# Transformer layer with differential and stick-breaking attention and product-key experts

A Trainium2 kernel in raw Bass, and a series of changes to it. Each change is traced through the code, then its result is given.

The kernel runs in stages, each a block with one program per engine and semaphores between them: constants, input projection, key and value preparation, decode attention, and a tile loop that joins prefill attention, merge and experts. The projection streams 512-column weight chunks through two `wbuf` slots, accumulates in six PSUM banks, and copies results through three `pout` slots to `proj_d`. The last block walks eight full tiles and one 64-row tile, and the experts of tile t - 1 run in the step of tile t. There the sync engine loads tiles and weights, GpSimd gathers expert rows, TensorE sums into banks 0 and 1, and ScalarE copies those sums into `y_sb`. VectorE then normalises `y_sb` in place and the sync engine stores it, with `s_yc`, `s_y_out` and `s_yst` ordering these uses.

## The inputs

The reference program's inputs, by name, type and shape:

~~~text
x_prompt: float32 [1, 1024, 1024]
x_sample: float32 [8, 8, 1024]
cache_k_diff: float32 [1, 20, 128, 4, 128]
cache_v_diff: float32 [1, 20, 128, 4, 128]
cache_k_sb: float32 [1, 20, 128, 8, 64]
cache_v_sb: float32 [1, 20, 128, 8, 64]
page_table: int32 [8, 2]
rel_bias: float32 [32, 4]
norm_mix: float32 [1, 1024]
w_in: float32 [1, 1024, 5120]
lambda_q1: float32 [1, 64]
lambda_k1: float32 [1, 64]
lambda_q2: float32 [1, 64]
lambda_k2: float32 [1, 64]
subln_gain: float32 [1, 128]
w_proj_diff: float32 [1, 512, 1024]
w_proj_sb: float32 [1, 512, 1024]
w_out: float32 [1, 1024, 1024]
norm_ffn: float32 [1, 1024]
peer_w_query: float32 [1, 1024, 1024]
peer_sub_keys: float32 [1, 8, 2, 128, 64]
peer_u: float32 [1, 16384, 1024]
peer_v: float32 [1, 16384, 1024]
norm_final: float32 [1024]
~~~

## The kernel

This version passes the check below. Parts that the changes do not touch are left out, as marked.

~~~python
from contextlib import ExitStack
import numpy as np
import concourse.bass as bass
from concourse import mybir
F32 = mybir.dt.float32
U32 = mybir.dt.uint32
I32 = mybir.dt.int32
ALU = mybir.AluOpType
ACT = mybir.ActivationFunctionType
AX = mybir.AxisListType.X
ds = bass.ds
P = 128
D = 1024
KD = D // P
NPT = 8
NS = 64
SEQ = NPT * P
T = SEQ + NS
W_IN = 5120
CH = 512
NCH = W_IN // CH
HA = 4
HB = 8
NB_DEC = 8
TD = 8
SLABW = 2 * SEQ - P
PAGES = 2
PAST = PAGES * P
KS = PAST + TD
PH = 8
TK = 16
NSLOT = PH * TK
R = 8
NDG = 4
BUCKETS = 32
MAXD = 128
EPS = 1e-6
QA, KA, VA, QB, KB, VB, GA, GB = 0, 512, 1024, 1536, 2048, 2560, 3072, 4096
NEG = -1e30
LOWEST = -3.0e38
LAM_INIT = 0.2
RELW = 2 * SEQ
# ... lines 43 to 59 left out
def build(nc, a, o):
    ctx = ExitStack()
    nc.disable_value_cache = True
    def dram(name, shape):
        return nc.dram_tensor(name, shape, F32, kind="Internal").ap()
    def semaphore(name):
        return ctx.enter_context(nc.semaphore(name))
# ... lines 67 to 75 left out
    with ctx:
        ps = ctx.enter_context(nc.psum_tensor("ps", [P, 8, CH], F32))
        def both(b):
            return ps[:, b:b + 2, :].rearrange("p b c -> p (b c)")
        def keep(name, shape, dt=F32):
            return ctx.enter_context(nc.sbuf_tensor(name, shape, dt))
# ... lines 82 to 91 left out
        with ExitStack() as stage:
            def sb(name, shape, dt=F32):
                return stage.enter_context(nc.sbuf_tensor(name, shape, dt))
# ... lines 95 to 103 left out
            s_mask = semaphore("c_mask")
            s_gain = semaphore("c_gain")
            s_lam = semaphore("c_lam")
            s_subk = semaphore("c_subk")
            s_tab = semaphore("c_tab")
            s_ident = semaphore("c_ident")
            s_zero = semaphore("c_zero")
            s_dot = semaphore("c_dot")
            s_exp = semaphore("c_exp")
            s_link = semaphore("c_link")
            s_dist = semaphore("c_dist")
            s_dcopy = semaphore("c_dcopy")
            s_skT = semaphore("c_skT")
            s_skc = semaphore("c_skc")
            s_store = semaphore("c_store")
            with nc.Block() as block:
                @block.sync
                def _(sp):
                    sp.dma_start(table[:], a["mask_rows"]).then_inc(s_mask, 16)
                    sp.dma_start(hot[:], a["distance_onehot"]).then_inc(s_tab, 16)
                    sp.wait_ge(s_mask, 16)
                    sp.dma_start(table[0:BUCKETS, 0:HA], a["rel_bias"], allow_slow_non_contiguous=True).then_inc(s_tab, 16)
                    sp.dma_start(subk[:], a["peer_sub_keys"][0].rearrange("h c n e -> n h c e")).then_inc(s_subk, 16)
                    for n, name in enumerate(("lambda_q1", "lambda_k1", "lambda_q2", "lambda_k2")):
                        sp.dma_start(lams[:, n, :], a[name][0:1, :].broadcast_to([P, 64])).then_inc(s_lam, 16)
                    sp.dma_start(gain_mix[:], a["norm_mix"][0:1, :].broadcast_to([P, D])).then_inc(s_gain, 16)
                    sp.dma_start(gain_ffn[:], a["norm_ffn"][0:1, :].broadcast_to([P, D])).then_inc(s_gain, 16)
                    sp.dma_start(gain_fin[:], a["norm_final"].rearrange("(o d) -> o d", o=1).broadcast_to([P, D])).then_inc(s_gain, 16)
                    sp.dma_start(gain_sub[:], a["subln_gain"][0:1, :].broadcast_to([P, P])).then_inc(s_gain, 16)
                    sp.wait_ge(s_dcopy, 4)
                    sp.dma_start(dist_d[:, :], dist[:]).then_inc(s_store, 16)
                    sp.wait_ge(s_store, 16)
                    sp.wait_ge(s_gain, 64)
                @block.gpsimd
                def _(pool):
                    pool.memset(ident[:], 0.0).then_inc(s_zero, 1)
                    pool.memset(subkT[:], 0.0).then_inc(s_zero, 1)
                    pool.memset(eps_t[:], EPS).then_inc(s_zero, 1)
                    pool.memset(one_t[:], 1.0).then_inc(s_zero, 1)
                    pool.iota(iota16[:], pattern=[[1, TK]], base=0, channel_multiplier=0,
                              allow_small_or_imprecise_dtypes=True).then_inc(s_zero, 1)
                    pool.wait_ge(s_zero, 1)
                    pool.affine_select(out=ident[:], in_=ident[:], compare_op=ALU.not_equal, fill=1.0,
                                       base=0, pattern=[[-1, P]], channel_multiplier=1).then_inc(s_ident, 1)
                @block.tensor
                def _(pe):
                    pe.wait_ge(s_tab, 32)
                    for c in range(4):
                        nc.tensor.matmul(ps[0:HA + 1, c, :], table[:], hot[:, c * CH:(c + 1) * CH],
                                         start=True, stop=True).then_inc(s_dist, 1)
                    pe.wait_ge(s_ident, 1)
                    pe.wait_ge(s_subk, 16)
                    for h in range(PH):
                        nc.tensor.transpose(ps[:, 4 + h // 4, (h % 4) * P:(h % 4 + 1) * P],
                                            subk[:, h].rearrange("n c e -> n (c e)"), ident[:]).then_inc(s_skT, 1)
                @block.vector
                def _(dve):
                    for c in range(4):
                        dve.wait_ge(s_dist, c + 1)
                        nc.vector.tensor_copy(dist[:, c * CH:(c + 1) * CH], ps[0:HA + 1, c, :]).then_inc(s_dcopy, 1)
                    dve.wait_ge(s_lam, 64)
                    for n in range(2):
                        nc.vector.tensor_tensor_reduce(out=prod[:, n, :], in0=lams[:, 2 * n, :], in1=lams[:, 2 * n + 1, :],
                                                       scale=1.0, scalar=0.0, op0=ALU.mult, op1=ALU.add,
                                                       accum_out=dots[:, n:n + 1]).then_inc(s_dot, 1)
                    dve.wait_ge(s_exp, 1)
                    nc.vector.tensor_tensor(diff[:], expd[:, 1:2], expd[:, 0:1], ALU.subtract).then_inc(s_link, 1)
                    dve.wait_ge(s_link, 1)
                    nc.vector.tensor_scalar_add(neg_lam[:], diff[:], -LAM_INIT).then_inc(s_link, 1)
                    dve.wait_ge(s_gain, 64)
                    nc.vector.tensor_scalar_mul(gain_sub[:], gain_sub[:], 1.0 - LAM_INIT).then_inc(s_link, 1)
                    dve.wait_ge(s_skT, PH)
                    dve.wait_ge(s_zero, 2)
                    for half in range(2):
                        rows = slice(64 * half, 64 * half + 64)
                        nc.vector.tensor_copy(subkT[rows, :, half * P:(half + 1) * P],
                                              both(4)[rows, :].rearrange("p (h n) -> p h n", n=P)).then_inc(s_skc, 1)
                @block.scalar
                def _(act):
                    act.wait_ge(s_dot, 2)
                    nc.scalar.activation(expd[:], dots[:], ACT.Exp).then_inc(s_exp, 1)
        with ExitStack() as stage:
            def sb(name, shape, dt=F32):
                return stage.enter_context(nc.sbuf_tensor(name, shape, dt))
# ... lines 188 to 194 left out
            rstd = sb("rstd", [P, 2])
            pout = sb("pout", [P, 3, CH])
            s_x = [semaphore(f"p_x{n}") for n in range(2)]
            s_w = [semaphore(f"p_w{n}") for n in range(2)]
            s_sum = semaphore("p_sum")
            s_rms = semaphore("p_rms")
            s_rstd = semaphore("p_rstd")
            s_xn = semaphore("p_xn")
            s_xT = semaphore("p_xT")
            s_xTc = semaphore("p_xTc")
            s_mm = semaphore("p_mm")
            s_ev = semaphore("p_ev")
            s_st = [semaphore(f"p_st{n}") for n in range(3)]
            s_turn_pool = semaphore("p_turn_pool")
            s_turn_act = semaphore("p_turn_act")
            tiles = [(t, P) for t in range(NPT)] + [(NPT, NS)]
            NT = len(tiles)
            with nc.Block() as block:
                def load_x(sp, t):
                    src = x_all[0][t * P:(t + 1) * P, :] if t < NPT else x_all[1]
                    sp.dma_start(xin[0:tiles[t][1], t % 2, :], src).then_inc(s_x[t % 2], 16)
                @block.sync
                def _(sp):
                    load_x(sp, 0)
                    load_x(sp, 1)
                    for n in range(2):
                        sp.dma_start(wbuf[:, n], w_in[:, :, n * CH:(n + 1) * CH]).then_inc(s_w[n], 16)
                    for t in range(2, NT):
                        sp.wait_ge(s_xn, t - 1)
                        load_x(sp, t)
                    with sp.Fori(0, NCH // 2 - 1) as i:
                        for n in range(2):
                            src = sp.snap(i * (2 * CH) + (2 + n) * CH)
                            sp.wait_ge(s_mm, i * (2 * NT) + (n + 1) * NT)
                            sp.dma_start(wbuf[:, n], w_in[:, :, ds(src, CH)]).then_inc(s_w[n], 16)
                @block.gpsimd
                def _(pool):
                    with pool.Fori(0, NCH // 2) as i:
                        for c in range(2):
                            for t, rows in tiles:
                                k = c * NT + t
                                col = pool.snap(i * (2 * CH) + c * CH)
                                pool.wait_ge(s_ev, i * (2 * NT) + k + 1)
                                pool.sem_inc(s_turn_pool, 1)
                                pool.dma_start(proj_d[t * P:t * P + rows, ds(col, CH)],
                                               pout[0:rows, k % 3, :]).then_inc(s_st[k % 3], 16)
                    for n in range(3):
                        pool.wait_ge(s_st[n], 16 * NCH * NT // 3)
                @block.vector
                def _(dve):
                    for t, rows in tiles:
                        b = t % 2
                        dve.wait_ge(s_x[b], 16 * (t // 2 + 1))
                        if t:
                            dve.wait_ge(s_sum, t)
                        nc.vector.tensor_tensor_reduce(out=sq[0:rows, :], in0=xin[0:rows, b, :], in1=xin[0:rows, b, :],
                                                       scale=1.0, scalar=0.0, op0=ALU.mult, op1=ALU.add,
                                                       accum_out=ssum[0:rows, b:b + 1]).then_inc(s_sum, 1)
                        dve.wait_ge(s_rms, t + 1)
                        nc.vector.reciprocal(rstd[0:rows, b:b + 1], rms[0:rows, b:b + 1]).then_inc(s_rstd, 1)
                        dve.wait_ge(s_rstd, t + 1)
                        if t >= 2:
                            dve.wait_ge(s_xT, 2 * (t - 1))
                        nc.vector.scalar_tensor_tensor(out=xn[0:rows, b, :], in0=xin[0:rows, b, :],
                                                       scalar=rstd[0:rows, b:b + 1], in1=gain_mix[0:rows, :],
                                                       op0=ALU.mult, op1=ALU.mult).then_inc(s_xn, 1)
                @block.scalar
                def _(act):
                    for t, rows in tiles:
                        b = t % 2
                        act.wait_ge(s_sum, t + 1)
                        nc.scalar.activation(rms[0:rows, b:b + 1], ssum[0:rows, b:b + 1], ACT.Sqrt,
                                             bias=eps_t[0:rows, :], scale=1.0 / D).then_inc(s_rms, 1)
                        for g in range(2):
                            act.wait_ge(s_xT, 2 * t + g + 1)
                            nc.scalar.copy(xnT[:, 4 * g:4 * g + 4, t * P:t * P + rows],
                                           ps[:, g, :].rearrange("p (k r) -> p k r", r=P)[:, :, 0:rows]).then_inc(s_xTc, 1)
                    with act.Fori(0, NCH // 2) as i:
                        for c in range(2):
                            for t, rows in tiles:
                                k = c * NT + t
                                act.wait_ge(s_mm, i * (2 * NT) + k + 1)
                                act.sem_inc(s_turn_act, 1)
                                act.wait_ge(s_st[k % 3], i * (16 * 2 * NT // 3) + 16 * (k // 3))
                                nc.scalar.copy(pout[0:rows, k % 3, :], ps[0:rows, k % 6 + 2, :]).then_inc(s_ev, 1)
                @block.tensor
                def _(pe):
                    for t, rows in tiles:
                        pe.wait_ge(s_xn, t + 1)
                        for g in range(2):
                            if t:
# ... lines 286 to 290 left out
                            m.then_inc(s_xT, 1)
                    pe.wait_ge(s_xTc, 2 * NT)
                    def chunk(c, i, after):
                        pe.wait_ge(s_w[c], i * 16 + 16)
                        for t, rows in tiles:
                            k = c * NT + t
                            if after is not None:
                                pe.wait_ge(s_ev, after + k - 5)
                            elif k >= 6:
                                pe.wait_ge(s_ev, k - 5)
                            for kt in range(KD):
                                m = nc.tensor.matmul(ps[0:rows, k % 6 + 2, :], xnT[:, kt, t * P:t * P + rows],
                                                     wbuf[:, c, kt, :], start=(kt == 0), stop=(kt == KD - 1))
                            m.then_inc(s_mm, 1)
                    for c in range(2):
                        chunk(c, 0, None)
                    with pe.Fori(1, NCH // 2) as i:
                        for c in range(2):
                            chunk(c, i, i * (2 * NT))
        keyT = keep("keyT", [P, KD, SEQ])
        val = keep("val", [P, NPT, D])
        with ExitStack() as stage:
            kst = stage.enter_context(nc.sbuf_tensor("kst", [P, 2, D], F32))
            flip = stage.enter_context(nc.sbuf_tensor("flip", [P, P], F32))
            climb = stage.enter_context(nc.sbuf_tensor("climb", [P, HA + 1, SLABW], F32))
            slab = stage.enter_context(nc.sbuf_tensor("slab", [P, HA + 1, SLABW], F32))
            QW = SLABW // 4
            s_climb = semaphore("k_climb")
            s_flip = semaphore("k_flip")
            s_mm = semaphore("k_mm")
            s_slab = semaphore("k_slab")
            s_slab_out = semaphore("k_slab_out")
            s_v = semaphore("k_v")
            s_k = [semaphore(f"k_k{n}") for n in range(2)]
            s_kT = semaphore("k_kT")
            s_kTc = semaphore("k_kTc")
            s_out = semaphore("k_out")
            with nc.Block() as block:
                @block.sync
                def _(sp):
                    for r in range(HA + 1):
                        sp.dma_start(climb[:, r, :], bass.AP(tensor=dist_d.tensor, offset=r * RELW,
                                                             ap=[[1, P], [1, SLABW]])).then_inc(s_climb, 16)
                    for t in range(NPT):
                        b = t % 2
                        if t >= 2:
                            sp.wait_ge(s_kT, 2 * (t - 1))
                        for n, col in enumerate((KA, KB)):
                            sp.dma_start(kst[:, b, n * CH:(n + 1) * CH],
                                         proj_d[t * P:(t + 1) * P, col:col + CH]).then_inc(s_k[b], 16)
                    sp.wait_ge(s_slab, 4 * (HA + 1))
                    sp.dma_start(slab_d.rearrange("r p c -> p r c"), slab[:]).then_inc(s_slab_out, 16)
                    sp.wait_ge(s_slab_out, 16)
                @block.gpsimd
                def _(pool):
                    pool.memset(flip[:], 0.0).then_inc(s_flip, 1)
                    pool.wait_ge(s_flip, 1)
                    pool.affine_select(out=flip[:], in_=flip[:], compare_op=ALU.not_equal, fill=1.0,
                                       base=1 - P, pattern=[[1, P]], channel_multiplier=1).then_inc(s_flip, 1)
                    for n, col in enumerate((VA, VB)):
                        pool.dma_start(val[:, :, n * CH:(n + 1) * CH],
                                       proj_d[0:SEQ, col:col + CH].rearrange("(t p) c -> p t c", p=P)).then_inc(s_v, 16)
                    for group, (r0, r1) in zip(kv_out, ((0, SEQ), (SEQ, T))):
                        for dst, col in zip(group, (KA, VA, KB, VB)):
                            pool.dma_start(dst, proj_d[r0:r1, col:col + CH]).then_inc(s_out, 16)
                    pool.wait_ge(s_v, 32)
                    pool.wait_ge(s_out, 16 * 8)
                @block.tensor
                def _(pe):
                    for t in range(NPT):
                        pe.wait_ge(s_k[t % 2], 32 * (t // 2 + 1))
                        for g in range(2):
                            if t:
                                pe.wait_ge(s_kTc, 2 * (t - 1) + g + 1)
                            for k in range(4):
                                u = 4 * g + k
                                m = nc.tensor.transpose(ps[:, g, k * P:(k + 1) * P],
                                                        kst[:, t % 2, u * P:(u + 1) * P], ident[:])
                            m.then_inc(s_kT, 1)
                    pe.wait_ge(s_flip, 2)
                    pe.wait_ge(s_climb, 16 * (HA + 1))
                    for n in range(4 * (HA + 1)):
                        if n >= 4:
                            pe.wait_ge(s_slab, n - 3)
                        c = (n % 4) * QW
                        nc.tensor.matmul(ps[:, 2 + n % 4, 0:QW], flip[:], climb[:, n // 4, c:c + QW],
                                         start=True, stop=True).then_inc(s_mm, 1)
                @block.vector
                def _(dve):
                    for n in range(4 * (HA + 1)):
                        dve.wait_ge(s_mm, n + 1)
                        c = (n % 4) * QW
                        nc.vector.tensor_copy(slab[:, n // 4, c:c + QW], ps[:, 2 + n % 4, 0:QW]).then_inc(s_slab, 1)
                @block.scalar
                def _(act):
                    for t in range(NPT):
                        for g in range(2):
                            act.wait_ge(s_kT, 2 * t + g + 1)
                            nc.scalar.copy(keyT[:, 4 * g:4 * g + 4, t * P:(t + 1) * P],
                                           ps[:, g, :].rearrange("p (u r) -> p u r", r=P)).then_inc(s_kTc, 1)
        with ExitStack() as stage:
            def sb(name, shape, dt=F32):
                return stage.enter_context(nc.sbuf_tensor(name, shape, dt))
# ... lines 394 to 414 left out
            s_qk = semaphore("s_qk")
            s_pt = semaphore("s_pt")
            s_add = semaphore("s_add")
            s_page = semaphore("s_page")
            s_val = [semaphore(f"s_val{n}") for n in range(2)]
            s_z = semaphore("s_z")
            s_qT = semaphore("s_qT")
            s_qTc = semaphore("s_qTc")
            s_blk = semaphore("s_blk")
            s_kT = semaphore("s_kT")
            s_kTc = semaphore("s_kTc")
            s_S = semaphore("s_S")
            s_sa = semaphore("s_sa")
            s_act = semaphore("s_act")
            s_dve = semaphore("s_dve")
            s_prob = semaphore("s_prob")
            s_T = semaphore("s_T")
            s_Tc = semaphore("s_Tc")
            s_pd = semaphore("s_pd")
            s_O = semaphore("s_O")
            s_Oc = semaphore("s_Oc")
            s_store = semaphore("s_store")
            s_link2 = semaphore("s_pTnew")
            A, B = slice(0, HA * 2 * TD), slice(HA * 2 * TD, P)
            KC = (P, P, TD)
# ... lines 440 to 442 left out
            with nc.Block() as block:
# ... lines 444 to 471 left out
                def _(pool):
                    pool.memset(qblk[:], 0.0).then_inc(s_z, 1)
                    for b in range(NB_DEC):
                        rows = slice(b * TD, (b + 1) * TD)
                        pool.wait_ge(s_Oc, 2 * b + 2)
                        for h in range(HA):
                            pool.dma_start(attn_d[rows, h * P:(h + 1) * P],
                                           oa[h * TD:(h + 1) * TD, h * P:(h + 1) * P]).then_inc(s_store, 16)
                        for h in range(HB):
                            pool.dma_start(attn_d[rows, CH + h * 64:CH + (h + 1) * 64],
                                           ob[h * TD:(h + 1) * TD, h * 64:(h + 1) * 64]).then_inc(s_store, 16)
                    pool.wait_ge(s_store, 16 * NB_DEC * (HA + HB))
# ... lines 484 to 533 left out
                def _(act):
# ... lines 535 to 537 left out
                    act.wait_ge(s_qT, 2)
                    nc.scalar.copy(knT[:], ps[:, 1, :].rearrange("p (u r) -> p u r", r=NS)).then_inc(s_qTc, 1)
                    act.wait_ge(s_qTc, 2)
                    def take_keys(b):
                        if b:
                            act.wait_ge(s_S, b)
                        for g in range(PAGES):
                            for j in range(2):
                                act.wait_ge(s_kT, 4 * b + 2 * g + j + 1)
                                nc.scalar.copy(kT[:, 4 * j:4 * j + 4, g * P:(g + 1) * P],
                                               ps[:, 2 * g + j, :].rearrange("p (u r) -> p u r", r=P)).then_inc(s_kTc, 1)
                        nc.scalar.copy(kT[:, :, PAST:KS], knT[:, :, b * TD:(b + 1) * TD]).then_inc(s_kTc, 1)
                    take_keys(0)
                    for b in range(NB_DEC):
# ... lines 552 to 563 left out
                        act.wait_ge(s_T, b + 1)
                        nc.scalar.copy(pT[:, 0:2, :], ps[:, 5, 0:2 * P].rearrange("p (c r) -> p c r", r=P)).then_inc(s_Tc, 0 + 1)
                @block.vector
                def _(dve):
# ... lines 568 to 611 left out
        with ExitStack() as stage:
            def sb(name, shape, dt=F32):
                return stage.enter_context(nc.sbuf_tensor(name, shape, dt))
# ... lines 615 to 665 left out
            s_qin = semaphore("a_qin")
            s_bias = [semaphore(f"a_bias{n}") for n in range(2)]
            s_bmask = semaphore("a_bmask")
            s_S = [semaphore(f"a_S{n}") for n in range(2)]
            s_Sr = [semaphore(f"a_Sr{n}") for n in range(2)]
            s_nm = semaphore("a_nm")
            s_exp = semaphore("a_exp")
            s_softc = semaphore("a_softc")
            s_soft = semaphore("a_soft")
            s_w = semaphore("a_w")
            s_pA = semaphore("a_pA")
            s_pB = semaphore("a_pB")
            s_T = semaphore("t_full")
            s_Tc = semaphore("t_taken")
            s_PV = semaphore("a_PV")
            s_Oc = semaphore("a_Oc")
            s_oin = semaphore("m_oin")
            s_adve = semaphore("a_dve")
            s_gin = semaphore("m_gin")
            s_xin = semaphore("m_xin")
            s_wr = [semaphore(f"m_wr{n}") for n in range(4)]
            s_wu = semaphore("m_wu")
            s_sig = semaphore("m_sig")
            s_ssh = semaphore("m_ssh")
            s_rmsh = semaphore("m_rmsh")
            s_mdve = semaphore("m_dve")
            s_On = semaphore("m_On")
            s_m = semaphore("m_m")
            s_h = semaphore("m_h")
            s_ssx = semaphore("r_ssx")
            s_rmsx = semaphore("r_rmsx")
            s_rdve = semaphore("r_dve")
            s_xn = semaphore("r_xn")
            s_qc = semaphore("r_qc")
            s_sc = semaphore("r_sc")
            s_scr = semaphore("r_scr")
            s_route = semaphore("r_route")
            s_shift = semaphore("r_shift")
            s_gexp = semaphore("r_gexp")
            s_idx = semaphore("r_idx")
            s_ring = [semaphore(f"e_ring{n}") for n in range(R)]
            s_dot = semaphore("e_dot")
            s_sum = semaphore("e_sum")
            s_idxv = semaphore("e_idxv")
            s_gelu = semaphore("e_gelu")
            s_wgt = semaphore("e_wgt")
            s_diag = semaphore("e_diag")
            s_res = semaphore("e_res")
            s_yc = semaphore("f_yc")
            s_ssy = semaphore("f_ssy")
            s_rmsy = semaphore("f_rmsy")
            s_fdve = semaphore("f_dve")
            s_y_out = semaphore("f_y")
            s_yst = semaphore("f_yst")
            turn = {n: semaphore(f"turn_{n}") for n in ("sync", "pool", "act", "dve")}
            NTB = 34
            NW = 24
# ... lines 723 to 733 left out
            def tile(t):
                return slice(t * P, t * P + P) if isinstance(t, int) else ds(t * P, P)
            def rows_of(t):
                return NS if isinstance(t, int) and t == NPT else P
            def window(row, t, kw):
                first = SLABW - SEQ - t * P
                return slab_d[row, :, first:first + kw] if isinstance(t, int) else slab_d[row, :, ds(first, kw)]
            def sync_attend(sp, t, kw):
                rows = tile(t)
                if not (isinstance(t, int) and t == 0):
                    sp.wait_ge(s_T, (t - 1) * NTB + (28))
                    sp.sem_inc(turn["sync"], 1)
                for n, col in enumerate((QA, QB)):
                    sp.dma_start(o_sb[:, n * CH:(n + 1) * CH], proj_d[rows, col:col + CH]).then_inc(s_qin, 16)
                wins = [window(u, t, kw) for u in range(HA + 1)]
                sp.wait_ge(s_route, t)
                sp.sem_inc(turn["sync"], 1)
                for u in range(HA):
                    if u >= 2:
                        sp.wait_ge(s_Sr[1], t * 8 + u - 1)
                        sp.sem_inc(turn["sync"], 1)
                    sp.dma_start(bias[:, u % 2, 0:kw], wins[u]).then_inc(s_bias[u % 2], 16)
                    if u == 1:
                        sp.dma_start(bmask[:, 0:kw], wins[HA]).then_inc(s_bmask, 16)
            def sync_merge(sp, t):
                n_rows = rows_of(t)
                if n_rows == P:
                    x_src, g_src = x_all[0][tile(t), :], proj_d[tile(t), GA:W_IN]
                    sp.wait_ge(s_S[1], t * 8 + 8)
                    sp.sem_inc(turn["sync"], 1)
                    sp.dma_start(gates[:], g_src).then_inc(s_gin, 16)
                    sp.wait_ge(s_Sr[1], t * 8 + 3)
                    sp.sem_inc(turn["sync"], 1)
                    sp.dma_start(x_sb, x_src).then_inc(s_xin, 16)
                    sp.wait_ge(s_pB, t * 8 + 8)
                    sp.sem_inc(turn["sync"], 1)
                else:
                    sp.wait_ge(s_T, (t - 1) * NTB + 28)
                    sp.sem_inc(turn["sync"], 1)
                    sp.dma_start(o_sb[0:NS, :], attn_d[:, :]).then_inc(s_oin, 16)
                    sp.wait_ge(s_route, t)
                    sp.sem_inc(turn["sync"], 1)
                    sp.dma_start(gates[0:NS, :], proj_d[SEQ:T, GA:W_IN]).then_inc(s_gin, 16)
                    sp.dma_start(x_sb[0:NS, :], x_all[1]).then_inc(s_xin, 16)
                for n in range(NW):
                    for name, first, last in (("w_proj_diff", 0, 4), ("w_proj_sb", 4, 8), ("w_out", 8, 16),
                                              ("peer_w_query", 16, 24)):
                        if first <= n < last:
                            src = a[name][0][(n - first) * P:(n - first + 1) * P, :]
                    if n >= 4:
                        sp.wait_ge(s_wu, t * NW + n - 3)
                        sp.sem_inc(turn["sync"], 1)
                    sp.dma_start(wring[:, n % 4, :], src).then_inc(s_wr[n % 4], 16)
            def sync_finish(sp, e):
                dst = y_out[0][tile(e), :] if rows_of(e) == P else y_out[1]
                sp.wait_ge(s_y_out, e + 1)
                sp.sem_inc(turn["sync"], 1)
                sp.dma_start(dst, y_sb[0:rows_of(e), :]).then_inc(s_yst, 16)
            def gather(pool, e, table, idx, phase):
                n = rows_of(e)
                for s in range(NSLOT):
# ... lines 795 to 798 left out
                    pool.wait_ge(*free)
                    pool.sem_inc(turn["pool"], 1)
                    pool.indirect_dma_start(ring[0:n, s % R, :], None, table,
                                            bass.IndirectOffsetOnAxis(ap=idx[0:n, s:s + 1], axis=0)).then_inc(s_ring[s % R], 16)
            def arrived(e, phase, s):
                return s_ring[s % R], (e * (2 * NSLOT // R) + phase * (NSLOT // R) + s // R + 1) * 16
            def pool_experts(pool, e):
                pool.wait_ge(s_route, e + 1)
                pool.sem_inc(turn["pool"], 1)
                gather(pool, e, a["peer_u"][0], idx_u, 0)
                pool.wait_ge(s_idxv, e + 1)
                pool.sem_inc(turn["pool"], 1)
                gather(pool, e, a["peer_v"][0], idx_v, 1)
            pe_T = Steps(s_T, NTB)
# ... lines 813 to 893 left out
                        m = nc.tensor.matmul(ps[0:n, 2 + h // 2, (h % 2) * 2 * P:(h % 2 + 1) * 2 * P], pTr[:, h, 0:n],
                                             subkT[:, h, :], start=True, stop=True)
                    m.then_inc(s_sc, 1)
            def pe_experts(pe, e, k):
                n = rows_of(e)
                if k == 0:
                    pe.wait_ge(s_yc, e)
                    pe.wait_ge(s_h, e + 1)
                    for c in range(2):
                        m = nc.tensor.matmul(ps[0:n, c, :], ident[0:n, 0:n], h_sb[0:n, c * CH:(c + 1) * CH],
                                             start=True, stop=False)
                    m.then_inc(s_res, 1)
                for s in range(k * TK, (k + 1) * TK):
# ... lines 907 to 913 left out
            def act_take(act, dst, n, scale=None):
                act.wait_ge(s_T, act_T.value + 1)
                src = ps[:, 6, 0:dst.shape[1] * P].rearrange("p (k r) -> p k r", r=P)[:, :, 0:n]
                if scale is None:
                    act_T.raised_by(nc.scalar.copy(dst[:, :, 0:n], src))
                else:
                    act_T.raised_by(nc.scalar.activation(dst[:, :, 0:n], src, ACT.Copy, scale=scale))
            def act_attend(act, t, kw):
                nb = kw // P // 2
                act_T.begin(t)
                act.wait_ge(s_route, t)
                act.sem_inc(turn["act"], 1)
                for g in range(2):
                    act_take(act, qT[:, 4 * g:4 * g + 4, :], P, scale=0.125)
                for u in range(8):
# ... lines 929 to 951 left out
                    if u % 4 == 3:
                        act.wait_ge(s_PV, t * 12 + (4 if u == 3 else 12))
                        nc.scalar.copy(o_sb[:, (u // 4) * CH:(u // 4 + 1) * CH], ps[:, 7, :]).then_inc(s_Oc, 1)
            def act_merge(act, t, piece):
                n = rows_of(t)
# ... lines 957 to 973 left out
                elif piece == 4:
                    act.wait_ge(s_wu, t * NW + 24)
                    nc.scalar.copy(q_sb[0:n, :], both(4)[0:n, :]).then_inc(s_qc, 1)
                    take_two()
                elif piece == 7:
# ... lines 979 to 984 left out
            def act_experts(act, e, k):
                n = rows_of(e)
                if k == 0:
                    act.wait_ge(s_wgt, e + 1)
                    act.sem_inc(turn["act"], 1)
                for s in range(k * TK, (k + 1) * TK):
                    act.wait_ge(s_sum, e * NSLOT + s + 1 - NDG + R)
                    nc.scalar.activation(diag[0:n, s % NDG, 0:n], ident[0:n, 0:n], ACT.Copy, scale=wgt[0:n, s:s + 1]).then_inc(s_diag, 1)
            def act_finish(act, e, part):
                n = rows_of(e)
                if part == 0:
                    act.wait_ge(s_sum, e * NSLOT + NSLOT + R)
                    act.sem_inc(turn["act"], 1)
                    act.wait_ge(s_yst, e * 16)
                    nc.scalar.copy(y_sb[0:n, :], both(0)[0:n, :]).then_inc(s_yc, 1)
                    act.wait_ge(s_ssy, e + 1)
                    nc.scalar.activation(rmsy[0:n, :], ssy[0:n, :], ACT.Sqrt, bias=eps_t[0:n, :], scale=1.0 / D).then_inc(s_rmsy, 1)
            lk = {"a": Steps(s_adve, 4 * 3 + 4 * 4), "m": Steps(s_mdve, 3), "r": Steps(s_rdve, 21), "f": Steps(s_fdve, 1)}
            def chain(name, instruction):
                lk[name].raised_by(instruction)
            def linked(dve, name):
                dve.wait_ge(lk[name].sem, lk[name].value)
                dve.sem_inc(turn["dve"], 1)
            def dve_attend(dve, t, u, part, kw):
                if u == 0 and part == 0:
                    lk["a"].begin(t)
                    dve.wait_ge(s_wu, t * NW)
                if part == 0:
# ... lines 1013 to 1016 left out
                    if u <= HA:
                        dve.wait_ge(s_pA, t * 4 + u)
                        dve.sem_inc(turn["dve"], 1)
                    for hf in range(2):
                        if u == 0 or u > HA:
                            dve.wait_ge(s_pB, t * 8 + (0 if u == 0 else 2 * (u - HA) - 1 + hf))
                            dve.sem_inc(turn["dve"], 1)
                        dve.wait_ge(s_S[hf], t * 8 + u + 1)
                        dve.sem_inc(turn["dve"], 1)
                        src = both(2 + 2 * hf)[:, 0:kw]
                        if u < HA:
# ... lines 1028 to 1046 left out
                else:
# ... lines 1048 to 1051 left out
                    for hf in range(2):
                        dve.wait_ge(s_T, t * NTB + 2 * (4 + 2 * (u - HA) + hf))
                        dve.sem_inc(turn["dve"], 1)
                        dve.wait_ge(s_adve, lk["a"].value - 1)
                        m = nc.vector.tensor_tensor_scan(out=prob[:, hf, kw - 1::-1],
# ... lines 1057 to 1062 left out
            def dve_merge(dve, t, piece):
# ... lines 1064 to 1086 left out
                elif piece == 1:
                    dve.wait_ge(s_sig, t + 1)
                    dve.sem_inc(turn["dve"], 1)
                    dve.wait_ge(s_wu, t * NW + 8)
                    chain("m", nc.vector.tensor_tensor(mixed[0:n, :], both(2)[0:n, :], gates[0:n, 0:D], ALU.mult))
# ... lines 1092 to 1198 left out
                nc.vector.tensor_copy(idx_v[0:n, :], idx_u[0:n, :]).then_inc(s_idxv, 1)
                dve.wait_ge(s_gelu, e + 1)
                nc.vector.tensor_tensor(wgt[0:n, :], act_u[0:n, :], gate[0:n].rearrange("p h k -> p (h k)"), ALU.mult).then_inc(s_wgt, 1)
            def dve_finish(dve, e):
                n = rows_of(e)
                lk["f"].begin(e)
                dve.wait_ge(s_yc, e + 1)
                nc.vector.tensor_tensor_reduce(out=ysq[0:n, :], in0=y_sb[0:n, :], in1=y_sb[0:n, :], scale=1.0, scalar=0.0,
                                               op0=ALU.mult, op1=ALU.add, accum_out=ssy[0:n, :]).then_inc(s_ssy, 1)
                dve.wait_ge(s_rmsy, e + 1)
                chain("f", nc.vector.reciprocal(rsy[0:n, :], rmsy[0:n, :]))
                linked(dve, "f")
                nc.vector.scalar_tensor_tensor(out=y_sb[0:n, :], in0=y_sb[0:n, :], scalar=rsy[0:n, :], in1=gain_fin[0:n, :],
                                               op0=ALU.mult, op1=ALU.mult).then_inc(s_y_out, 1)
            PIECES = 8
            def tiles_of(eng, step):
                step(0, CH)
                with eng.Fori(1, NPT // 2) as t:
                    step(t, CH)
                with eng.Fori(NPT // 2, NPT) as t:
                    step(t, SEQ)
                step(NPT, None)
                step(NPT + 1, None)
            def before(t):
                return None if isinstance(t, int) and t == 0 else t - 1
            def mixes(t):
                return not (isinstance(t, int) and t > NPT)
            with nc.Block() as block:
                @block.sync
                def _(sp):
                    def step(t, kw):
                        if kw:
                            sync_attend(sp, t, kw)
                        if mixes(t):
                            sync_merge(sp, t)
                        if before(t) is not None:
                            sync_finish(sp, before(t))
                    tiles_of(sp, step)
                    sp.wait_ge(s_yst, 16 * (NPT + 1))
                @block.gpsimd
                def _(pool):
                    with pool.Fori(0, NPT) as e:
                        pool_experts(pool, e)
                    pool_experts(pool, NPT)
                @block.tensor
                def _(pe):
                    pe.sem_inc(s_sum, R)
                    def step(t, kw):
                        if kw:
                            pe_attend(pe, t, kw)
                        for k in range(PIECES):
                            if before(t) is not None:
                                pe_experts(pe, before(t), k)
                            if mixes(t):
                                pe_merge(pe, t, k)
                    tiles_of(pe, step)
                @block.scalar
                def _(act):
                    def step(t, kw):
                        if kw:
                            act_attend(act, t, kw)
                        if before(t) is not None:
                            act_gelu(act, before(t))
                        for k in range(PIECES):
                            if before(t) is not None:
                                act_experts(act, before(t), k)
                            if mixes(t):
                                act_merge(act, t, k)
                        if before(t) is not None:
                            act_finish(act, before(t), 0)
                    tiles_of(act, step)
                @block.vector
                def _(dve):
                    def step(t, kw):
                        for g in range(NSLOT // 8):
                            if before(t) is not None:
                                dve_dots(dve, before(t), g)
                            if kw:
                                dve_attend(dve, t, g // 2, g % 2, kw)
                        if before(t) is not None:
                            dve_weights(dve, before(t))
                        for k in range(PIECES):
                            if mixes(t):
                                dve_merge(dve, t, k)
                        if before(t) is not None:
                            dve_finish(dve, before(t))
                    tiles_of(dve, step)
OUTS = [(1, SEQ, D), (NB_DEC, TD, D),
        (1, 1, SEQ, HA, 128), (1, 1, SEQ, HA, 128), (1, 1, SEQ, HB, 64), (1, 1, SEQ, HB, 64),
        (1, NB_DEC, TD, HA, 128), (1, NB_DEC, TD, HA, 128), (1, NB_DEC, TD, HB, 64), (1, NB_DEC, TD, HB, 64)]
def kernel(**inputs):
    import concourse.bacc as bacc
    from concourse.bass_utils import run_bass_kernel_spmd
    nc = bacc.Bacc("TRN2", target_bir_lowering=False, num_devices=1)
# ... lines 1293 to 1296 left out
    for name, v in given.items():
        arrays[f"in_{name}"] = v
        args[name] = nc.dram_tensor(f"in_{name}", v.shape, mybir.dt.from_np(v.dtype), kind="ExternalInput").ap()
    outs = [nc.dram_tensor(f"out_{n}", shape, F32, kind="ExternalOutput").ap() for n, shape in enumerate(OUTS)]
# ... lines 1301 to 1304 left out
~~~

## The check

Each version is built for the chip and then run in the instruction-level simulator with its race detector on. The run must end, and the outputs must be finite and agree with the reference within bounds. A version can fail by a data race (a PSUM bank conflict among them), a semaphore race, a deadlock, NaN or inf, wrong values, a read of memory that it has not written, or a refusal by the build. The simulator fills memory that was never written with NaN and refuses most reads of bytes that still belong to an earlier tile.

## Change 1, to the kernel above

~~~diff
--- before.py
+++ after.py
@@ -897,7 +897,7 @@
             def pe_experts(pe, e, k):
                 n = rows_of(e)
                 if k == 0:
-                    pe.wait_ge(s_yc, e)
+                    pe.wait_ge(s_yc, e + 1)
                     pe.wait_ge(s_h, e + 1)
                     for c in range(2):
                         m = nc.tensor.matmul(ps[0:n, c, :], ident[0:n, 0:n], h_sb[0:n, c * CH:(c + 1) * CH],
@@ -995,7 +995,7 @@
                 if part == 0:
                     act.wait_ge(s_sum, e * NSLOT + NSLOT + R)
                     act.sem_inc(turn["act"], 1)
-                    act.wait_ge(s_yst, e * 16)
+                    act.wait_ge(s_yst, e * 16 + 16)
                     nc.scalar.copy(y_sb[0:n, :], both(0)[0:n, :]).then_inc(s_yc, 1)
                     act.wait_ge(s_ssy, e + 1)
                     nc.scalar.activation(rmsy[0:n, :], ssy[0:n, :], ACT.Sqrt, bias=eps_t[0:n, :], scale=1.0 / D).then_inc(s_rmsy, 1)
@@ -1202,7 +1202,7 @@
             def dve_finish(dve, e):
                 n = rows_of(e)
                 lk["f"].begin(e)
-                dve.wait_ge(s_yc, e + 1)
+                dve.wait_ge(s_yc, e + 2)
                 nc.vector.tensor_tensor_reduce(out=ysq[0:n, :], in0=y_sb[0:n, :], in1=y_sb[0:n, :], scale=1.0, scalar=0.0,
                                                op0=ALU.mult, op1=ALU.add, accum_out=ssy[0:n, :]).then_inc(s_ssy, 1)
                 dve.wait_ge(s_rmsy, e + 1)
@@ -1233,8 +1233,9 @@
                             sync_merge(sp, t)
                         if before(t) is not None:
                             sync_finish(sp, before(t))
+                    sp.sem_inc(s_yst, 16)
                     tiles_of(sp, step)
-                    sp.wait_ge(s_yst, 16 * (NPT + 1))
+                    sp.wait_ge(s_yst, 16 * (NPT + 2))
                 @block.gpsimd
                 def _(pool):
                     with pool.Fori(0, NPT) as e:
@@ -1254,6 +1255,7 @@
                     tiles_of(pe, step)
                 @block.scalar
                 def _(act):
+                    act.sem_inc(s_yc, 1)
                     def step(t, kw):
                         if kw:
                             act_attend(act, t, kw)
~~~

The change starts s_yc at 1 and s_yst at 16 through increments ahead of the tile loops, and raises the printed waits on both to match. Two things are to be checked: whether the s_yst waits in act_finish and at the sync engine's end demand the same stores as before, and whether every s_yc wait, in pe_experts and dve_finish, demands the same copy of y_sb.

`sp.sem_inc(s_yst, 16)` stands ahead of `tiles_of(sp, step)` with no wait before it, and each store adds 16. After stores 0 to e - 1 the count is 16 + 16e, exactly the `e * 16 + 16` that `act_finish` asks; tile 0 asks 16, present before any store. Per the Trainium skill's DMA page, only the full 16 means a transfer is done. Partial increments cannot mix here: store e follows `s_y_out`, which follows copy e, which follows store e - 1, so one store is in flight at a time. The last wait, 16 * 10 = 160, equals 16 plus nine stores.

`act.sem_inc(s_yc, 1)` opens the ACT program, and each copy adds 1, so copy e brings the count to e + 2. In `pe_experts`, `e + 1` means the opening 1 plus copies 0 to e - 1: banks 0 and 1 are restarted with `start=True` only after the previous sums were read. Tile 0 asks 1, which depends on no matmul, so PE and ACT do not block each other. In `dve_finish`, `e + 2` is reached only by copy e itself, so DVE reads a filled `y_sb`.

Verdict: it passes the check.

Result: the version passed the check.

## Change 2, on top of change 1

~~~diff
--- before.py
+++ after.py
@@ -269,14 +269,19 @@
                             act.wait_ge(s_xT, 2 * t + g + 1)
                             nc.scalar.copy(xnT[:, 4 * g:4 * g + 4, t * P:t * P + rows],
                                            ps[:, g, :].rearrange("p (k r) -> p k r", r=P)[:, :, 0:rows]).then_inc(s_xTc, 1)
-                    with act.Fori(0, NCH // 2) as i:
+                    def take(c, i):
+                        for t, rows in tiles:
+                            k = c * NT + t
+                            act.wait_ge(s_mm, i * (2 * NT) + k + 1)
+                            act.sem_inc(s_turn_act, 1)
+                            if k >= 3 or not isinstance(i, int):
+                                act.wait_ge(s_st[k % 3], i * (16 * 2 * NT // 3) + 16 * (k // 3))
+                            nc.scalar.copy(pout[0:rows, k % 3, :], ps[0:rows, k % 6 + 2, :]).then_inc(s_ev, 1)
+                    for c in range(2):
+                        take(c, 0)
+                    with act.Fori(1, NCH // 2) as i:
                         for c in range(2):
-                            for t, rows in tiles:
-                                k = c * NT + t
-                                act.wait_ge(s_mm, i * (2 * NT) + k + 1)
-                                act.sem_inc(s_turn_act, 1)
-                                act.wait_ge(s_st[k % 3], i * (16 * 2 * NT // 3) + 16 * (k // 3))
-                                nc.scalar.copy(pout[0:rows, k % 3, :], ps[0:rows, k % 6 + 2, :]).then_inc(s_ev, 1)
+                            take(c, i)
                 @block.tensor
                 def _(pe):
                     for t, rows in tiles:
~~~

The change moves the scalar engine's first pass over the projection chunks out of its Fori into a helper, take, and omits the s_st wait for that pass's first three copies. Two things are to be checked: whether those three copies write pout slots that no earlier store reads, and whether the s_mm, s_st and s_ev counts stay in step with the other engines when the loop starts at 1.

In the first pass, k = 0, 1 and 2 copy into `pout` slots 0, 1 and 2, each for the first time. GpSimd's store from a slot stands behind `pool.wait_ge(s_ev, i * (2 * NT) + k + 1)`, which only that copy's own increment can meet. No store reads these slots earlier, and the omitted threshold is 16 * (k // 3) = 0. From k = 3 the condition is true: that copy asks 16 on `s_st[0]`, the store of k = 0.

NT is 9, so one pass holds 18 copies. `take(0, 0)` and `take(1, 0)` make k = 0 to 17, and `act.Fori(1, NCH // 2)` makes four more passes: 18 + 72 = 90. PE splits its chunks the same way and raises `s_mm` 90 times, matching `i * (2 * NT) + k + 1`. Each slot is stored six times a pass, 96 counts, which is `16 * 2 * NT // 3`. At i = 1, k = 0 the wait asks 96, all of the first pass; `i` is no int there, so every copy waits. `s_ev` rises 18 a pass, as PE's `after + k - 5` and GpSimd's thresholds assume. Since 18 divides by 3 and 6, slots and banks line up across passes.

Verdict: it passes the check.

Result: the version passed the check.

## Change 3, to the kernel above

~~~diff
--- before.py
+++ after.py
@@ -1254,6 +1254,7 @@
                     tiles_of(pe, step)
                 @block.scalar
                 def _(act):
+                    act.sem_inc(s_yc, 1)
                     def step(t, kw):
                         if kw:
                             act_attend(act, t, kw)
~~~

The change adds one increment of s_yc on the scalar engine ahead of its tile loop and leaves every wait as it was. Two things are to be checked: whether the s_yc wait in pe_experts is met only after act_finish has read the previous tile's sums from both(0), and whether the s_yc wait in dve_finish is met only after the current tile's copy into y_sb.

`act.sem_inc(s_yc, 1)` opens the ACT program, so `s_yc` runs one ahead of the copies: 1 before any copy, e + 2 after copy e. `pe.wait_ge(s_yc, e)` asks 0 for tile 0 and 1 for tile 1, and the extra increment supplies that 1. From e = 1 the wait no longer covers ACT's read of `both(0)` for tile e - 1, although the next matmuls restart banks 0 and 1 with `start=True`. No fault of this kind can come before tile 1's experts, in the step for t = 2; the one below belongs to the step for t = 1.

For e = 0, `dve_finish` executes `dve.wait_ge(s_yc, e + 1)`, which asks 1 and is met by the extra increment alone. Its next instruction, `tensor_tensor_reduce`, reads `y_sb`. The copy that fills `y_sb` for tile 0 comes at the end of ACT's step, after every `act_experts` piece and behind `s_sum` at 128 + 8 = 136. No wait now holds DVE's read behind that copy. DVE reads `y_sb` while it is still unwritten, which the check refuses; on a chip the mean square would come from stale bytes.

Verdict: it reads memory that it has not written, or goes out of bounds.

Result: the version read memory that it had not written, or went out of bounds.

~~~text
RuntimeError: Attempt to read data for sbuf tensor t_y_sb (id: 67) accessed memory that's uninitialized
~~~

## Change 4, on top of change 2

~~~diff
--- before.py
+++ after.py
@@ -1000,7 +1000,7 @@
                 if part == 0:
                     act.wait_ge(s_sum, e * NSLOT + NSLOT + R)
                     act.sem_inc(turn["act"], 1)
-                    act.wait_ge(s_yst, e * 16 + 16)
+                    act.wait_ge(s_yst, e * 16)
                     nc.scalar.copy(y_sb[0:n, :], both(0)[0:n, :]).then_inc(s_yc, 1)
                     act.wait_ge(s_ssy, e + 1)
                     nc.scalar.activation(rmsy[0:n, :], ssy[0:n, :], ACT.Sqrt, bias=eps_t[0:n, :], scale=1.0 / D).then_inc(s_rmsy, 1)
~~~

The change lowers the s_yst wait in act_finish from e * 16 + 16 to e * 16, leaving the sync engine's initial increment and final wait on s_yst in place. Two things are to be checked: whether the copy into y_sb starts only after the previous tile's store has finished reading it, and whether the sync engine's final wait still covers every store from sync_finish.

`y_sb` is a single buffer. ACT's copy for tile e writes it, and the store of tile e - 1 in `sync_finish` is the previous reader. In the version it starts from, `s_yst` opens at 16 and each store adds 16, so it holds 16 + 16e once stores 0 to e - 1 are complete. The lowered wait asks 16e, and the opening 16 plus e - 1 stores already give that. Store e - 1 is the one left out.

In `step(NPT + 1, None)` e is 8. DVE's last instruction for tile 7 raises `s_y_out`, on which sync issues that tile's store. DVE moves on and raises `s_wgt`; ACT's `diag` copies and the expert products follow, and `s_sum` lets ACT into `act_finish`. There 16 + 7 * 16 = 8 * 16 satisfies the wait. `kw` is None and `mixes(t)` is false, so sync has no load in this step. ACT's write and the eighth store's read of `y_sb` are unordered: a data race.

The final wait asks 16 * (NPT + 2) = 160, which is 16 plus nine stores, so it still covers every store; it stands after the tile loop and cannot order that copy.

Verdict: it fails with a data race.

Result: the version failed with a data race.

~~~text
RaceCondition: Single-core race (core 0)
WRITE(t_y_sb) without proper synchronization with prior op READ(t_y_sb) that updates f_yst to 144, but this WRITE only waited on f_yst >= 128. The prior op is SDMA packets on HWDGE queue of SP (qSPDynamicHW) engines 0,1,2,3,4,5,6,7,8,9,10,11,12,13,14,15 (#453 on engine 0).
Prior Instruction I-3816 :  SP DMACopy out=[dt.float32@out_0_set+917504:[[1024, 128], [1, 1024]]] in=[dt.float32@t_y_sb_set:[[1024, 128], [1, 1024]]] queue=qSPDynamicHW mode=Copy oob_is_err=True cce_op=AluOpType.bypass single_packet=False ant_dge_precooked=True  update:S[f_yst]+=16
Current Instruction I-18936 : ACT TensorCopy wait:S[f_yst]>=128 out=[dt.float32@t_y_sb_set:[[1024, 64], [1, 1024]]] in=[dt.float32@ps_set:[[4096, 64], [1, 1024]]]  update:S[f_yc]++1
~~~
